# Transformer block: convolution mixing, attention and feed-forward layers in split fp32

A Trainium2 kernel in Tile, and a series of changes to it. Each change is traced through the code, then its result is given.

Each fp32 matrix product of the projections in `up_units` and `down_units` runs as three TensorE matmuls on high and low parts (`mm3`), accumulated in the eight `pspool` banks and evacuated by VectorE or ScalarE. A `Ticker` interleaves the phases: `after(n, fn)` traces `fn` n ticks later, so the tick arithmetic fixes the order in which instructions stand in the code. In attention, 160 steps (eight head pairs, 20 steps each) transpose probability tiles with `turn` and multiply them with `value` `VLAG` steps later, two ticks per step, while `feed` slips in units of the last value projection and of the output projection. Tiles come from `spool` (23 slots) and `hpool` (14 slots), and `l_dram`, `o_dram`, `q`, `k` and `v` pass through DRAM tiles. Dependencies between instructions are found from the order of the code, so a read traced before its write does not wait for that write.

## The inputs

The reference program's inputs, by name, type and shape:

~~~text
x: float32 [1, 1024, 1024]
even_norm_g: float32 [1, 1024]
even_w_in: float32 [1, 1024, 2048]
even_b_in: float32 [1, 2048]
even_v_ln_g: float32 [1, 512]
even_v_ln_b: float32 [1, 512]
even_w_s: float32 [1, 8, 128, 128]
even_b_s: float32 [1, 8, 128]
even_conv_w: float32 [1, 31, 512]
even_conv_b: float32 [1, 512]
even_conv_ln_g: float32 [1, 512]
even_conv_ln_b: float32 [1, 512]
even_w_out: float32 [1, 1024, 1024]
odd_norm_g: float32 [1, 1024]
odd_w_qkv: float32 [1, 1024, 3072]
odd_w_o: float32 [1, 1024, 1024]
ffn_norm_g: float32 [2, 1024]
ffn_w_up: float32 [2, 1024, 5632]
ffn_conv_w: float32 [2, 3, 5632]
ffn_conv_b: float32 [2, 5632]
ffn_w_down: float32 [2, 2816, 1024]
final_norm_g: float32 [1024]
~~~

## The kernel

This version passes the check below. Parts that the changes do not touch are left out, as marked.

~~~python
from collections import deque
from contextlib import ExitStack
import numpy as np
import concourse.bass as bass
import concourse.tile as tile
from concourse import mybir
from concourse.masks import make_identity
from concourse._compat import with_exitstack
F32 = mybir.dt.float32
F32R = mybir.dt.float32r
AF = mybir.ActivationFunctionType
ALU = mybir.AluOpType
P = 128
D = 1024
S = 1024
NT = S // P
KT = D // P
HALF = 512
DEPTH = 2
AW = 512
NC4 = AW // P
A_HEADS = 8
CONV_W = 31
HD = 64
D_FF = 2816
NPAIR = D_FF // P
EPS = 1e-6
NEG = -1e30
O_GROUPS = ((0, 1), (2, 3, 4), (5, 6, 7))
DMA_TAPS = (6, 10, 9, 7)
PE_TAPS = 12
PE_TAPS_AT = 2
DIAG_AT = 12
DMA_PACE = 3
DMA_STEPS = 8
NORM_POOL = 6
N_EXTRA = 4
N_EXTRA2 = 2
V_LAG = 9
V_LOW = 2
MIX_LAG = 8
W_AT = 6
W_DELAY = 6
U_AHEAD = 16
U_NEXT = 2
V_SLACK = 2.5
QKV_ORDER = (("v", 0), ("v", 1), ("kq", 0), ("kq", 1), ("kq", 2), ("kq", 3),
             ("kq", 4), ("kq", 5), ("kq", 6), ("kq", 7), ("v", 2), ("v", 3))
LEAD = 7
VLAG = 4
SET_AT = 11
O_PACE = 5
O_LAST_AT = 12
O_OPEN = 6
S_STEPS = ((3, 0, 0), (3, 1, 1), (2, 0, 4), (2, 1, 5), (0, 0, 7), (0, 1, 8), (1, 0, 8), (1, 1, 9))
LATE_SPLIT = 6
LATE_FIRST = 6
O_RATES = (0.25, 0.25, 0.3, 0.3, 0.3, 0.4, 0.4, 0.4)
H_TILES = 14
S_TILES = 23
NKP = NPAIR // 2
D_TAIL = 6
RAMP_AT = 56
W_SUMS_FROM = 4
W_SUMS_UP = 9
W_SUMS_AT = 20
START_AT = 8
N_PLAIN = 2
class Ticker:
# ... lines 70 to 73 left out
    def after(self, n, fn, late=0):
        self.due.setdefault(self.t + n, []).append((late, len(self.due), fn))
    def tick(self, n=1):
        for _ in range(n):
            self.t += 1
            for _, _, fn in sorted(self.due.pop(self.t, []), key=lambda e: e[0]):
                fn()
            for h in self.hooks:
                h()
    def until(self, cond):
        guard = 0
        while not cond():
            self.tick()
            guard += 1
            assert guard < 10000
# ... lines 89 to 105 left out
    def step(self, us):
        self.backlog = max(0.0, self.backlog - us)
@with_exitstack
def block_kernel(ctx, tc, io, out):
# ... lines 110 to 116 left out
    cpool = ctx.enter_context(tc.tile_pool(name="cpool", bufs=1))
    smpool = ctx.enter_context(tc.tile_pool(name="smpool", bufs=6))
    hpool = ctx.enter_context(tc.tile_pool(name="hpool", bufs=H_TILES))
    spool = ctx.enter_context(tc.tile_pool(name="spool", bufs=S_TILES))
    pspool = ctx.enter_context(
        tc.tile_pool(name="pspool", bufs=8, space=bass.MemoryType.PSUM))
    dpool = ctx.enter_context(
        tc.tile_pool(name="dpool", bufs=1, space=bass.MemoryType.DRAM))
    uid = [0]
    def nm(base):
        uid[0] += 1
        return f"{base}_{uid[0]}"
    def stile(shape=(P, D), dt=F32, name="s"):
        return spool.tile(list(shape), dt, tag="s", name=nm(name))
    def bank(name="ps"):
        return pspool.tile([P, HALF], F32, tag="ps", name=nm(name))
    def htile(shape=(P, 2, D), dt=F32R, name="h"):
        return hpool.tile(list(shape), dt, tag="h", name=nm(name))
    def hpair(shape, name):
        t = htile([P, 2, int(np.prod(shape[1:]))], name=name)
        if len(shape) == 2:
            return t[:, 0, :], t[:, 1, :]
        a, b = shape[1:]
        return tuple(t[:, z, :].rearrange("p (a b) -> p a b", a=a, b=b) for z in range(2))
    ident = cpool.tile([P, P], F32, tag="ident", name="ident")
    make_identity(nc, ident)
    mhalf = cpool.tile([P, 4], F32, tag="mhalf", name="mhalf")
    nc.gpsimd.memset(mhalf, -0.5)
    def param(key, shape, l=None):
        t = cpool.tile(list(shape), F32, tag=key, name=nm(key))
        nc.sync.dma_start(t, io[key] if l is None else io[key][l])
        return t
    def f32v(ap):
        return ap.bitcast(F32)
    def hi_of(hi, src):
        nc.scalar.copy(hi, src)
    def lo_of(lo, src, hi, eng=None):
        (eng or vec).tensor_tensor(lo, src, f32v(hi), op=ALU.subtract)
    def split(src, hi, lo, eng=None):
        hi_of(hi, src)
        lo_of(lo, src, hi, eng)
    class Weights:
        def __init__(self, groups):
# ... lines 160 to 166 left out
            self.lo_at = 1
        def fetch(self):
            if self.nf < len(self.items):
                raw = stile(name="wr")
                nc.sync.dma_start(raw, self.items[self.nf])
                self.nf += 1
                self.raws.append(raw)
        def split_next(self, now=False):
            if not self.raws:
                self.fetch()
# ... lines 177 to 180 left out
            hi_of(hi, raw)
            def low():
                lo_of(lo, raw, hi, self.lo_eng)
                self.fetch()
# ... lines 185 to 189 left out
        def take(self, spread, delay=0):
# ... lines 191 to 199 left out
            return ws
    def mm3(out_ap, st, mv, first, last):
        nc.tensor.matmul(out_ap, st[0], mv[0], start=first, stop=False)
        nc.tensor.matmul(out_ap, st[0], mv[1], start=False, stop=False)
        nc.tensor.matmul(out_ap, st[1], mv[0], start=False, stop=last)
    def col(i):
        return slice(i, i + 1)
    def inv_sqrt_seed(sm, v, y0):
        pool.tensor_tensor(sm[:, y0], sm[:, v], mhalf[:, :v.stop - v.start], op=ALU.pow)
# ... lines 209 to 217 left out
    def inv_sqrt(sm, v, y0, t, y):
        inv_sqrt_seed(sm, v, y0)
        inv_sqrt_newton(sm, v, y0, t, y)
    def load_gain(row):
        gb = stile(name="gb")
        nc.sync.dma_start(gb, io["norm_g"][row:row + 1, :].partition_broadcast(P))
        return gb
    def operand(name):
        return tuple(htile([P, 4, HALF], name=name + z) for z in "hl")
    class Normed:
        def __init__(self, raw=False, keep=None):
            self.blocks = {}
            self.done = [0, 0]
            self.raw = {} if raw else None
            self.keep = keep
        def block(self, t, b):
            if (t, b) not in self.blocks:
                self.blocks[(t, b)] = operand("hT")
            return self.blocks[(t, b)]
        def at(self, t):
            def pick(k, cs=slice(0, HALF)):
                hi, lo = self.block(t, k // 4)
                return hi[:, k % 4, cs], lo[:, k % 4, cs]
            return pick
        def wait(self, t):
            tk.until(lambda: self.done[t] == 4)
            return self.at(t)
# ... lines 245 to 247 left out
    def rms_start(x_t):
        xn = stile(name="xn")
        sm = smpool.tile([P, 8], F32, tag="sm", name=nm("sm"))
# ... lines 251 to 257 left out
        return xn, sm, mean, root
    def rms_scale(xn, sm, x_t, gb, on_pool):
        if on_pool:
            nc.scalar.activation(xn, x_t, AF.Copy, scale=sm[:, 4:5])
            pool.tensor_tensor(xn, xn, gb, op=ALU.mult)
        else:
            vec.scalar_tensor_tensor(xn, x_t, sm[:, 4:5], gb,
                                           op0=ALU.mult, op1=ALU.mult)
    def norm_tile(i, x_t, gb, hT, on_pool, start=False, more=0):
        st = {}
        extra = N_EXTRA + more if on_pool else N_EXTRA2
        def a():
            st["xn"], st["sm"], st["mean"], st["root"] = rms_start(x_t)
        def c():
            st["root"]()
            rms_scale(st["xn"], st["sm"], x_t, gb, on_pool)
        def d():
            st["ps"] = []
            for b in range(2):
                ps = bank("psn")
                for k in range(4):
                    ks = slice((4 * b + k) * P, (4 * b + k + 1) * P)
                    nc.tensor.transpose(ps[:, k * P:(k + 1) * P], st["xn"][:, ks], ident)
                st["ps"].append(ps)
# ... lines 282 to 307 left out
        after(5 + extra, e)
    def first_half(hT, ws, outs):
        for q in range(2):
            x = hT.wait_tile(2 * q + 1)
            cs = slice(q * 256, q * 256 + 256)
            for n, (wh, wl) in enumerate(ws):
                whv = wh.rearrange("p (k c) -> p k c", k=KT)
                wlv = wl.rearrange("p (k c) -> p k c", k=KT)
                if q == 0:
                    outs[(n, 0)] = bank("psu")
                for k in range(KT):
                    mm3(outs[(n, 0)][:, cs], (whv[:, k, :], wlv[:, k, :]),
                        x(k, cs), k == 0, k == KT - 1)
                    if k % 4 == 3:
                        yield
    def up_units(hT, ws, outs, done=None, early=False, halves=(0, 1)):
        if early:
            yield from first_half(hT, ws, outs)
            for n in range(len(ws)):
                after(1, lambda n=n: done(n, 0))
        for t in halves[1:] if early else halves:
            x = hT.wait(t)
            for n, (wh, wl) in enumerate(ws):
                whv = wh.rearrange("p (k c) -> p k c", k=KT)
                wlv = wl.rearrange("p (k c) -> p k c", k=KT)
                ps = bank("psu")
                outs[(n, t)] = ps
                for k in range(KT):
                    mm3(ps, (whv[:, k, :], wlv[:, k, :]), x(k), k == 0, k == KT - 1)
                    if k == KT - 1 and done is not None:
                        after(1, lambda n=n, t=t: done(n, t))
                    if k % 2 == 1:
                        yield
    def drive(gen):
        for _ in gen:
            tick()
    def down_units(acts, ws, xs, then=None, to=None, tiles=range(NT)):
        to = to or xs
        n = len(ws)
        for i in tiles:
            for t in range(2):
                sl = slice(t * HALF, (t + 1) * HALF)
                ps = bank("psd")
                for j in range(n):
                    ah, al = acts[j]
                    mm3(ps, (ah(i), al(i)), (ws[j][0][:, sl], ws[j][1][:, sl]),
                        j == 0, j == n - 1)
                    if j % 2 == 1 and j < n - 1:
                        yield
                after(1, lambda i=i, sl=sl, ps=ps: vec.tensor_tensor(
                    to[i][:, sl], ps, xs[i][:, sl], op=ALU.add))
                yield
            if then is not None:
                after(1, lambda i=i: then(i))
    def down_group(*args, **kw):
        drive(down_units(*args, **kw))
    def tok_view(hi, lo):
        return (lambda i: hi[:, i * P:(i + 1) * P], lambda i: lo[:, i * P:(i + 1) * P])
    def mix(x_src, hT, then, late):
# ... lines 367 to 370 left out
        sides = dpool.tile([NC4, P, S], F32, tag="sides", name="sides")
# ... lines 372 to 426 left out
                def add():
                    if start:
                        nc.gpsimd.dma_start(sides[c], t)
                    else:
                        nc.gpsimd.dma_start(sides[c][:, s:], t[:, :S - s], accum_op=ALU.add)
                    if not dma_todo[c]:
                        after(1, close)
# ... lines 434 to 464 left out
        for c in range(NC4):
            outs, st = {}, {}
            def done(n, t, c=c, outs=outs, st=st):
                if n != 1:
                    return
                sl = slice(t * HALF, (t + 1) * HALF)
                if t == 0:
                    st["sig"], st["h"] = stile(name="sig"), stile(name="h")
                nc.scalar.activation(st["sig"][:, sl], outs[(1, t)], AF.Sigmoid,
                                     bias=b_in[:, 12 + c:13 + c])
                vec.scalar_tensor_tensor(
                    st["h"][:, sl], outs[(0, t)], b_in[:, 8 + c:9 + c], st["sig"][:, sl],
                    op0=ALU.add, op1=ALU.mult)
                if t == 1:
                    queue_conv(c, st["h"])
# ... lines 480 to 488 left out
        def v_chain(i, ps):
            e = i % 2
            if e == 0:
                v_pair["t"] = stile([P, 2, AW], name="vn")
                v_pair["sm"] = smpool.tile([P, 32], F32, tag="sm2", name=nm("sm2"), bufs=3)
# ... lines 494 to 507 left out
            def c(e):
                y = zs[:, e, :]
                vec.scalar_tensor_tensor(y, y, sm[:, 12 + 2 * e:13 + 2 * e], vgb[:, 0, :],
                                         op0=ALU.subtract, op1=ALU.mult)
                vec.scalar_tensor_tensor(y, y, sm[:, 22 + e:23 + e], vgb[:, 1, :],
                                         op0=ALU.mult, op1=ALU.add)
            def d(e):
                for p4 in range(NC4):
                    hi_of(vhs[p4][0][:, i - 1 + e, :], zs[:, e, p4 * P:(p4 + 1) * P])
# ... lines 517 to 533 left out
        for i in range(NT):
            if i == PE_TAPS_AT:
                pe_taps()
            x = hT.wait(i // 4)
            cs = slice((i % 4) * P, (i % 4 + 1) * P)
            ps = bank("psv")
# ... lines 540 to 578 left out
            def d():
                st["pt"] = []
                for t in range(2):
                    pt = bank("pst")
                    for i in range(4):
                        nc.tensor.transpose(pt[:, i * P:(i + 1) * P],
                                            st["mixed"][:, 4 * t + i, :], ident)
                    st["pt"].append(pt)
# ... lines 587 to 599 left out
        for c in range(NC4):
            outs = {}
            def done(n, t, c=c, outs=outs):
                if t == 0:
                    us[c] = stile(name="u")
                sl = slice(t * HALF, (t + 1) * HALF)
                nc.scalar.activation(us[c][:, sl], outs[(0, t)], AF.Gelu_apprx_tanh,
                                     bias=b_in[:, c:c + 1])
                if t == 1:
                    mix_pair(c)
# ... lines 610 to 614 left out
        def yb_chain(t):
            yns = [None] * 4
            sm = smpool.tile([P, 48], F32, tag="sm4", name=nm("sm4"), bufs=1)
# ... lines 618 to 637 left out
            def rows(q):
                if q % 2 == 0:
                    st["yn"] = stile([P, 2, AW], name="yn")
                yns[q] = yn = st["yn"][:, q % 2, :]
                nc.scalar.activation(yn, st["ps"][q], AF.Identity,
                                     bias=sm[:, 32 + q:33 + q], scale=sm[:, 44 + q:45 + q])
# ... lines 644 to 690 left out
        def yb_view(c):
            def pick(part):
                return lambda i: ybs[(i // 4, c // 2)][part][
                    :, c % 2, (i % 4) * P:(i % 4 + 1) * P]
# ... lines 695 to 704 left out
    class DownOperands:
        A = {"a11": 0, "a12": 1, "a22": 2, "s2": 3, "s3": 4, "s4": 5, "s1": 6}
        B = {"t1": 0, "t3": 1, "t4": 2, "t2": 3}
        def __init__(self, l):
            self.a = dpool.tile([NKP, 7, P, HALF], F32, tag=f"act{l}", name=f"act{l}")
            self.t = dpool.tile([NKP, 4, P, HALF], F32, tag=f"wt{l}", name=f"wt{l}")
            self.w = io["w_down"][l]
            self.rows, self.raw = {}, {}
        def put(self, j, y):
            n = j // 2
            if j % 2 == 0:
                self.rows[n] = y
                nc.sync.dma_start(self.a[n, 0], y[:, 0:HALF])
                return
            a1, a2 = (t.rearrange("p (z c) -> p z c", z=2) for t in (self.rows.pop(n), y))
            self.store(self.a, n, 1, a2)
            def sums():
                pool.tensor_tensor(a2[:, 1, :], a1[:, 1, :], a2[:, 1, :], op=ALU.add)
                pool.tensor_tensor(a1[:, 1, :], a1[:, 0, :], a1[:, 1, :], op=ALU.subtract)
                pool.tensor_tensor(a1[:, 0, :], a2[:, 1, :], a1[:, 0, :], op=ALU.subtract)
                pool.tensor_tensor(a2[:, 0, :], a2[:, 0, :], a1[:, 0, :], op=ALU.subtract)
                after(1, lambda: (self.store(self.a, n, 3, a1), self.store(self.a, n, 5, a2)))
            after(4, sums)
        def store(self, dst, n, z, t):
            nc.sync.dma_start(dst[n, z:z + 2].rearrange("z p c -> p z c"), t)
# ... lines 730 to 742 left out
        def load(self, a, b, n):
# ... lines 744 to 751 left out
            return t
    def up_phase(n_pairs, src, consumer, each=lambda j: None):
        raws = {}
        first = [[] for _ in range(N_PLAIN)]
        def fetch(j):
            if j < n_pairs:
                raws[j] = (stile(name="wr"), stile(name="wr"))
                for n, w in enumerate(src(j)):
                    nc.sync.dma_start(raws[j][n], w)
        def view(part):
            return part.rearrange("p (k c) -> p k c", k=4)
        def first_part(j):
# ... lines 764 to 778 left out
        def split_s(src, shape=(P, 2, HALF)):
# ... lines 780 to 782 left out
            return hi, lo
        def plan(j, lead, early=0):
            if j >= n_pairs:
                return
# ... lines 787 to 813 left out
            after(lead + 9, s4_parts)
        def product(ps, a, b, first, last):
            (ah, al), (bh, bl) = a, b
            ah, al = view(ah), view(al)
# ... lines 818 to 842 left out
        class Pair:
            def __init__(self, j, hT):
                self.hT, self.o, self.cv, self.sn = hT, prep[j], consumer(j), {}
            def part(self, key, e):
                return self.o[key][0][:, e, :], self.o[key][1][:, e, :]
            def snap(self, key):
# ... lines 849 to 885 left out
        def run(hT):
# ... lines 887 to 896 left out
            for j in range(N_PLAIN):
                gens.append(plain(j, hT))
                for _ in range(8):
                    next(gens[j])
                    tick()
            hT.wait(1)
            as_they_come()
            tk.hooks.remove(as_they_come)
# ... lines 905 to 924 left out
    def ffn_up(l, acts):
        fcw = param("fcw", [P, 2 * NPAIR, 3], l)
        fcb = param("fcb", [P, 2 * NPAIR], l)
        def base(y, c, m, sl):
            nc.scalar.activation(y[:, sl], c, AF.Identity, bias=fcb[:, m:m + 1],
                                 scale=fcw[:, m, 2:3])
        def taps(y, c, before, m, sl):
            for tap in (1, 0):
                s = 2 - tap
# ... lines 934 to 943 left out
        class Conv:
            def __init__(self, j):
                self.j, self.y, self.c, self.n = j, {}, {}, 0
            def put(self, n, t, c):
                if n not in self.y:
                    self.y[n] = stile(name="y")
                m = self.j + n * NPAIR
                self.c[(n, t)] = c
                base(self.y[n], c, m, halves[t])
                taps(self.y[n], c, self.c.get((n, 0)) if t else None, m, halves[t])
                self.n += 1
                if n == 0 and t == 1:
                    after(3, lambda: nc.scalar.activation(self.y[0], self.y[0], AF.Silu))
                if self.n == 4:
                    after(6, self.gate)
# ... lines 959 to 961 left out
        def src(j):
            return [io["w_up"][l, j + n * NPAIR].rearrange("p k c -> p (k c)")
                    for n in range(2)]
# ... lines 965 to 970 left out
    def ffn_down(l, acts, x_src, tails, then, late):
# ... lines 972 to 979 left out
        todo_f, todo_p = deque(steps), deque(steps)
        def part(q, n):
            raw = raws.pop((q, n)).rearrange("p z c -> p (z c)")
            if (q, n) in steps[-2:]:
                hi, lo = stile(dt=F32R, name="abh"), stile(dt=F32R, name="abl")
            else:
                hi, lo = hpair([P, D], "ab")
            hi_of(hi, raw)
            after(1, lambda: lo_of(lo, raw, hi))
            ops[(q, n)] = (hi, lo)
        def ahead(n_f, n_p, done):
            while todo_f and len(steps) - len(todo_f) < done + n_f:
                q, n = todo_f.popleft()
# ... lines 993 to 1002 left out
        side.update({(1, 2 + 3 * i): (last_sums, W_SUMS_UP + i)
                     for i in range(NKP - W_SUMS_UP)})
        def one(q, n, i, ps, first, last):
            hi, lo = ops[(q, n)]
            c = slice(i * P, (i + 1) * P)
# ... lines 1008 to 1010 left out
        def add(i, ps, blocks):
            for p, h in blocks:
                x = xs[4 * p + i][:, h * HALF:(h + 1) * HALF]
                vec.tensor_tensor(x, ps, x, op=ALU.add)
# ... lines 1015 to 1021 left out
        for q, (_, _, name, new, blocks) in enumerate(prods):
# ... lines 1023 to 1029 left out
            for m, (n, i) in enumerate(order):
# ... lines 1031 to 1046 left out
                if n == NKP - 1:
                    after(1, lambda i=i, ps=ps, to=blocks: add(i, ps, to))
                    if q in early:
                        after(2 + 3 * i, lambda t=early[q] + i: f.early(t, 1))
                    if q == 5:
                        after(3 + 3 * i, lambda i=i: f(i))
# ... lines 1053 to 1055 left out
    class Attention:
        def __init__(self):
            def dram(name, shape):
                return dpool.tile(list(shape), F32, tag=name, name=name)
            self.k, self.q, self.v = (dram(z + "_dram", [KT, 2, P, S]) for z in "kqv")
            self.l_dram = dram("l_dram", [KT, 16, P])
            self.o_dram = dram("o_dram", [KT, P, S])
            self.sets = {}
            self.late_ready = False
            def src(j):
                kind, n = QKV_ORDER[j]
                ms = (KT + n, n) if kind == "kq" else (2 * KT + 2 * n, 2 * KT + 2 * n + 1)
                return [io["w_qkv"][m].rearrange("p k c -> p (k c)") for m in ms]
            def each(j):
                if j == N_PLAIN:
                    self.cos, self.sin = (stile(name=k) for k in ("cos", "sin"))
                    nc.sync.dma_start(self.cos, io["cos"])
                    nc.sync.dma_start(self.sin, io["sin"])
                if j == len(QKV_ORDER) - 2:
                    self.mask = stile(name="mask")
                    nc.sync.dma_start(self.mask, io["mask"])
                    after(SET_AT, lambda: self.load_set(0))
                    after(2, self.late_weights)
            self.start, self.products = up_phase(len(QKV_ORDER) - 1, src, self.heads, each)
            self.src = src
        def project(self, hT):
            self.hT = hT
            self.tails = self.products(hT)
        def late_weights(self):
            self.late_w = []
            def one(src):
                raw = stile(name="wr")
                nc.sync.dma_start(raw, src)
                def parts():
                    hi, lo = stile(dt=F32R, name="wh"), stile(dt=F32R, name="wl")
                    hi_of(hi, raw)
                    after(1, lambda: lo_of(lo, raw, hi))
                    self.late_w.append((hi, lo))
                after(4, parts)
            for n, w in enumerate(self.src(len(QKV_ORDER) - 1)):
                after(1 + 2 * n, lambda w=w: one(w))
        def late_block(self):
            raw = htile([P, 4, HALF], F32, "hr")
            nc.sync.dma_start(raw, self.hT.keep.rearrange("i p c -> p i c"))
            def parts():
                hi, lo = self.hT.blocks[(1, 0)] = operand("hT")
                v = raw.rearrange("p i (k t) -> p k i t", k=4)
                hv, lv = (z.rearrange("p k (i t) -> p k i t", i=4) for z in (hi, lo))
                def low():
                    for k in range(4):
                        lo_of(lv[:, k], v[:, k], hv[:, k])
                    self.late_ready = True
                for k in range(4):
                    hi_of(hv[:, k], v[:, k])
                after(1, low)
            after(LATE_SPLIT, parts)
        def late_units(self):
            j = len(QKV_ORDER) - 1
            outs, cv = {}, self.heads(j)
            for t in range(2):
                while t and not self.late_ready:
                    yield "wait"
                yield from up_units(self.hT, self.late_w, outs,
                                    lambda n, t: cv.put(n, t, outs[(n, t)]), halves=(t,))
        def heads(self, j):
            kind, m = QKV_ORDER[j]
            raw, seen = {}, [0, 0]
            att = self
            class Take:
                def put(self, n, t, c):
                    if not seen[n]:
                        raw[n] = stile(name="r" + kind)
                    nc.scalar.copy(raw[n][:, t * HALF:(t + 1) * HALF], c)
                    seen[n] += 1
                    if seen[n] == 2:
                        if kind == "kq":
                            att.rotate(raw[n], (att.q if n else att.k)[m])
                        else:
                            att.turn_v(raw[n], 2 * m + n)
            return Take()
# ... lines 1136 to 1146 left out
            def add():
                vec.tensor_tensor(raw, raw, st["sw"], op=ALU.add)
# ... lines 1149 to 1154 left out
            def store():
                for z in range(2):
                    nc.sync.dma_start(dst[z], f32v(st["hl"[z]]))
# ... lines 1158 to 1179 left out
            def store():
                for e in range(2):
                    nc.sync.dma_start(self.v[hp, e],
                                      f32v(v2[e].rearrange("p t c -> p (t c)")))
            after(2, lambda: half(0))
            after(4, lambda: half(1))
        def load_set(self, hp):
            if hp >= KT:
                return
            st = {}
            def load(t, z, src):
                nc.sync.dma_start(f32v(t[z * HD:(z + 1) * HD, :, :]),
                                  src.rearrange("(e p) s -> p e s", e=2))
            def first():
                st["q1"], st["k"] = htile([P, 2, S], name="q"), htile([P, 2, S], name="k")
                for z in range(2):
                    load(st["q1"], z, self.q[hp, 0])
                for z in range(2):
                    load(st["k"], z, self.k[hp, z])
            def second():
                q2, v = htile([P, 2, S], name="q"), htile([P, 2, S], name="v")
                for z in range(2):
                    load(q2, z, self.q[hp, 1])
                nc.sync.dma_start(f32v(v), self.v[hp].rearrange("e p s -> p e s"))
                self.sets[hp] = (st["k"], (st["q1"], q2),
                                 v.rearrange("p e (t c) -> p e t c", c=P))
            first()
            after(2, second)
        def run(self, x_dram, then, late):
# ... lines 1209 to 1211 left out
            def scores(hp, e, qi, p):
                n = P * (qi + 1)
                if hp not in lsum:
                    lsum[hp] = smpool.tile([P, 16], F32, tag="lsum", name=nm("lsum"), bufs=2)
                sm = smpool.tile([P, 8], F32, tag="sma", name=nm("sma"))
# ... lines 1217 to 1220 left out
                for a, w in ((0, min(n, cut)), (cut, n - cut)):
# ... lines 1222 to 1225 left out
                    for z in range(2):
                        nc.tensor.matmul(ps[:, :ws], qs[z], k[:, a:a + ws],
                                         start=z == 0, stop=z == 1)
                    pss.append((a, w, ps))
                def top():
                    for a, w, ps in pss:
                        vec.tensor_tensor_reduce(
# ... lines 1233 to 1236 left out
                            accum_out=sm[:, 0:1] if a == 0 else sm[:, 1:2])
                def ex():
                    c = e * 8 + qi
                    m = 0 if n <= HALF else 1
                    nc.scalar.activation(p, p, AF.Exp, bias=sm[:, m:m + 1], scale=-1.0,
                                         accum_out=lsum[hp][:, c:c + 1])
                after(1, top, 1)
                after(5, ex, 2)
            JORDER = (3, 2, 0, 1)
            steps = [(hp, e, j, g) for hp in range(KT) for e in range(2) for j in JORDER
                     for g in range(j + 1)]
            s_at = {}
            for head in range(2 * KT):
                for j, odd, at in S_STEPS:
                    s_at.setdefault(10 * head + at - LEAD, []).append(
                        (head // 2, head % 2, j, odd))
            ptiles = {}
            def do_scores(hp, e, j, odd):
                n0, n1 = P * (2 * j + 1), P * (2 * j + 2)
                if not odd:
                    if n0 + n1 <= S:
                        t = stile(name="p")
                        ptiles[(hp, e, j)] = (t[:, :n0], t[:, n0:n0 + n1])
                    else:
                        ptiles[(hp, e, j)] = (stile(name="p")[:, :n0], None)
                elif ptiles[(hp, e, j)][1] is None:
                    ptiles[(hp, e, j)] = (ptiles[(hp, e, j)][0], stile(name="p")[:, :n1])
                scores(hp, e, 2 * j + odd, ptiles[(hp, e, j)][odd])
            diag = deque()
            def diag_tiles():
                for _ in range(VLAG):
                    tt = stile([P, 2, HALF], F32R, name="ttd")
                    pool.memset(f32v(tt[:, :, 0:P]), 0.0)
# ... lines 1270 to 1273 left out
            def turn(hp, e, j, g):
# ... lines 1275 to 1277 left out
                if g == j:
                    tt = diag[0]
                    diag.rotate(-1)
                else:
                    tt = stile([P, 2, HALF], F32R, name="tt")
                tts[(hp, e, j, g)] = tt
                c = 0
                for n, kb in enumerate(key_order(j, g)):
                    ks = slice(kb * P, (kb + 1) * P)
                    if kb == last:
                        c = P
                    else:
                        nc.tensor.transpose(pt[:, 256 * n:256 * n + P], pa[:, ks], ident)
                    nc.tensor.transpose(pt[:, 256 * n + P:256 * n + 256], pb[:, ks], ident)
                after(1, lambda: hi_of(tt[:, 0, c:], pt[:, c:]))
                after(3, lambda: lo_of(tt[:, 1, c:], pt[:, c:], tt[:, 0, c:]))
            def key_order(j, g):
                return (2 * g + 1, 2 * g) if g == j else (2 * g, 2 * g + 1)
            def value(hp, e, j, g):
                v2 = sets[hp][2][:, e]
                half = j // 2
                new = j in (3, 0) and g == 0
                if new:
                    pos[0] = bank("po")
                po = pos[0]
                c = slice((j % 2) * 256, (j % 2) * 256 + 256)
                tt = tts.pop((hp, e, j, g))
                last = 2 * j + 1
                for n, kb in enumerate(key_order(j, g)):
                    for z in range(2):
                        nc.tensor.matmul(po[:, c], v2[:, kb, :],
# ... lines 1309 to 1322 left out
            def finish_pair(hp):
                o, o2 = outs_o.pop(hp)
                eng = vec if hp == KT - 1 else pool
                ls = lsum[hp]
                st = {}
# ... lines 1328 to 1330 left out
                def b():
                    st["ps"] = bank("psl")
                    nc.tensor.transpose(st["ps"][0:16, 0:P], ls, ident)
                def c():
                    st["row"] = smpool.tile([16, P], F32, tag="lrow", name=nm("lrow"), bufs=1)
                    nc.scalar.copy(st["row"], st["ps"][0:16, 0:P])
                    nc.scalar.dma_start(l_dram[hp], st["row"])
                def d():
                    st["r"] = r = stile(name="r")
                    for e in range(2):
                        src = l_dram[hp, 8 * e:8 * e + 8, :].rearrange("a b -> (a b)")
                        nc.sync.dma_start(r[e * HD:(e + 1) * HD, :], src.partition_broadcast(HD))
                def f():
                    eng.tensor_tensor(o, o, st["r"], op=ALU.mult)
                    if hp < KT - 1:
                        nc.sync.dma_start(o_dram[hp], o)
                        if hp == O_GROUPS[0][-1]:
                            after(4, lambda: group(O_GROUPS[0]))
                    else:
                        o_split(hp, o)
                after(1, a)
                after(4, b)
                after(5, c)
                after(9, d)
                after(15, f)
            o_acts, w_o, xgs = {}, {}, {}
            def o_split(hp, o):
                oh, ol = hpair([P, S], "o")
                split(o, oh, ol, pool if hp < KT - 1 else None)
                after(3 if hp < KT - 1 else 1,
                      lambda: o_acts.update({hp: tok_view(oh, ol)}))
            def fetch(hp, w):
                t = stile(name="wr" if w else "ot")
                nc.sync.dma_start(t, io["w_o"][hp * P:(hp + 1) * P, :] if w else o_dram[hp])
                def parts():
                    if not w:
                        o_split(hp, t)
                        return
                    hi, lo = hpair([P, D], "w")
                    hi_of(hi, t)
                    after(1, lambda: lo_of(lo, t, hi))
                    after(2, lambda: w_o.update({hp: (hi, lo)}))
                after(12, parts)
            def group(ks):
                for m, (k, w) in enumerate((k, w) for k in ks for w in (True, False)):
                    after(1 + O_PACE * m, lambda k=k, w=w: fetch(k, w))
                if ks[0] != O_GROUPS[-1][0]:
                    xs_first(ks, O_PACE * (2 * len(ks) - 1))
            def xs_first(ks, n):
                xs = xgs[ks[0]] = {}
                for i in range(2):
                    after(n + 2 + i, lambda i=i: x_load(xs, i))
            def ready(ks):
                return all(k in o_acts and k in w_o for k in ks) and 1 in xgs[ks[0]]
            def x_load(xs, i):
                xs[i] = stile(name="x")
                nc.sync.dma_start(xs[i], x_dram[i * P:(i + 1) * P, :])
            def units():
                yield from self.late_units()
                for n, ks in enumerate(O_GROUPS[:-1]):
                    while ks[0] not in xgs or not ready(ks):
                        yield "wait"
                    xs = xgs[ks[0]]
                    def store(i, xs=xs):
                        nc.sync.dma_start(x_dram[i * P:(i + 1) * P, :], xs.pop(i))
                    for i in range(NT):
                        if i + 2 < NT:
                            x_load(xs, i + 2)
                        yield from down_units([o_acts[k] for k in ks], [w_o[k] for k in ks],
                                              xs, store, tiles=[i])
                    if n < len(O_GROUPS) - 2:
                        after(1, lambda n=n: group(O_GROUPS[n + 1]))
                    else:
                        after(1, lambda: fetch(KT - 1, True))
                        xs_first(O_GROUPS[-1], 1)
            fill = units()
            state = {"done": 0, "want": 0.0, "end": False}
            def feed(n):
                state["want"] += n
                while state["done"] < state["want"] and not state["end"]:
                    got = next(fill, "end")
                    if got == "end":
                        state["end"] = True
                    elif got == "wait":
                        state["want"] = state["done"]
                        break
                    state["done"] += 1
            diag_tiles()
            while self.tails:
                self.tails.popleft()()
            self.late_block()
            for _ in range(LATE_FIRST):
                feed(1)
                tick()
            for gi in range(-LEAD, 0):
                for a in s_at.get(gi, ()):
                    do_scores(*a)
                feed(1)
                tick(2)
            for gi, step in enumerate(steps):
                hp = step[0]
                if gi == len(steps) - O_LAST_AT:
                    group(O_GROUPS[-1][:-1])
                if gi % 20 == 0:
                    after(2 * VLAG + 2, lambda hp=hp: self.load_set(hp + 1))
                for a in s_at.get(gi, ()):
                    do_scores(*a)
                feed(O_RATES[hp] / 2)
                tick()
                turn(*step)
                feed(O_RATES[hp] / 2)
                if gi >= VLAG:
                    value(*steps[gi - VLAG])
                tick()
            for step in steps[-VLAG:]:
                feed(1)
                tick(2)
                value(*step)
            while not state["end"]:
                feed(1)
                tick()
            ks = O_GROUPS[-1]
            xn = xgs[ks[0]]
            n = len(ks) - 1
            tk.until(lambda: ready(ks[:n]))
            x_load(xn, 2)
            banks = [(i, t) for i in range(NT) for t in range(2)]
            ps = {}
            def part(b, js):
                i, t = b
                sl = slice(t * HALF, (t + 1) * HALF)
                if b not in ps:
                    ps[b] = bank("psd")
                for j in js:
                    (ah, al), w = o_acts[ks[j]], w_o[ks[j]]
                    mm3(ps[b], (ah(i), al(i)), [z[:, sl] for z in w], j == 0, j == n)
                    if j % 2 == 1 or j == n:
                        tick()
            for b in banks[:O_OPEN]:
                part(b, range(n))
            tk.until(lambda: ready(ks))
            late()
            f = then(xn)
            for m, b in enumerate(banks):
                i, t = b
                if t == 0 and i + 3 < NT:
                    x_load(xn, i + 3)
                part(b, (n,) if m < O_OPEN else range(n + 1))
                def add(b=b):
                    x = xn[b[0]][:, b[1] * HALF:(b[1] + 1) * HALF]
                    vec.tensor_tensor(x, ps[b], x, op=ALU.add)
                after(1, add)
                if t:
                    after(1, lambda i=i: f(i))
            return xn
    def rows(w, ks):
        return [w[k * P:(k + 1) * P, :] for k in ks]
    def mix_groups():
        w_in = [io["w_in"][m].rearrange("p k c -> p (k c)") for m in range(16)]
        g = [[w_in[8 + c], w_in[12 + c]] for c in range(NC4)]
        g += [[io["w_v"][k] for k in range(4)]]
        g += [[w_in[c]] for c in range(NC4)]
        return g + [rows(io["w_out"], ks) for ks in ((0, 1), (2, 3), (4, 5, 6, 7))]
    gain_row = {"mix": 0, "attn": 1, "ffn0": 2, "ffn1": 3}
    x_drams = {ph: dpool.tile([S, D], F32, tag=f"x_{ph}", name=f"x_{ph}")
               for ph in ("ffn0", "attn", "ffn1")}
    def norm_into(ph):
        gb = load_gain(gain_row[ph])
        hT = Normed(True, dpool.tile([4, P, HALF], F32, tag="keep", name="keep")
                    if ph == "attn" else None)
        def then(xs):
            def f(i):
                norm_tile(i, xs[i], gb, hT, i < NORM_POOL, more=2 * (ph == "ffn1"))
                nc.sync.dma_start(x_drams[ph][i * P:(i + 1) * P, :], xs[i])
            return f
        return hT, then
    def final(xs):
        gb = load_gain(4)
        st = {}
        def square(i, h):
            if i not in st:
                st[i] = stile(name="xn"), smpool.tile([P, 8], F32, tag="smf",
# ... lines 1513 to 1520 left out
        def f(i):
            xn, sm = st[i]
            x_t = xs[i]
            def mean():
                vec.scalar_tensor_tensor(sm[:, 1:2], sm[:, 0:1], 1.0 / D, sm[:, 6:7],
                                         op0=ALU.mult, op1=ALU.add)
                inv_sqrt_seed(sm, col(1), col(2))
            def fin():
                inv_sqrt_newton(sm, col(1), col(2), col(3), col(4))
                for t in range(2):
                    sl = slice(t * HALF, (t + 1) * HALF)
                    vec.scalar_tensor_tensor(xn[:, sl], x_t[:, sl], sm[:, 4:5], gb[:, sl],
                                             op0=ALU.mult, op1=ALU.mult)
                    nc.sync.dma_start(out[i * P:(i + 1) * P, sl], xn[:, sl])
            square(i, 0)
            after(1, mean, 1)
            after(2, fin, 1)
# ... lines 1538 to 1565 left out
        def __init__(self, ph):
            self.ph = ph
        def then(self, xs):
            self.hT, mk = norm_into(self.ph)
            return mk(xs)
# ... lines 1571 to 1611 left out
    def chan(v):
        return v.reshape(-1, P).T
# ... lines 1614 to 1638 left out
def kernel(**inputs):
# ... lines 1640 to 1645 left out
    for name, a in named.items():
        a = np.ascontiguousarray(a)
        arrays[f"in_{name}_dram"] = a
        io[name] = nc.dram_tensor(f"in_{name}_dram", a.shape, mybir.dt.from_np(a.dtype),
                                  kind="ExternalInput").ap()
    out = nc.dram_tensor("out_0_dram", (S, D), F32, kind="ExternalOutput").ap()
# ... lines 1652 to 1656 left out
~~~

## The check

Each version is built for the chip and then run in the instruction-level simulator with its race detector on. The run must end, and the outputs must be finite and agree with the reference within bounds. A version can fail by a data race (a PSUM bank conflict among them), a semaphore race, a deadlock, NaN or inf, wrong values, a read of memory that it has not written, or a refusal by the build. The simulator fills memory that was never written with NaN and refuses most reads of bytes that still belong to an earlier tile. Tile gives a tile its slot at its first write; tiles of one tag take their slots in the order in which the code first writes them, while other ready work may be reordered; a deadlock over slots is found when the kernel is built.

## Change 1, to the kernel above

~~~diff
--- before.py
+++ after.py
@@ -1334,7 +1334,7 @@
                 def c():
                     st["row"] = smpool.tile([16, P], F32, tag="lrow", name=nm("lrow"), bufs=1)
                     nc.scalar.copy(st["row"], st["ps"][0:16, 0:P])
-                    nc.scalar.dma_start(l_dram[hp], st["row"])
+                    nc.sync.dma_start(l_dram[hp], st["row"])
                 def d():
                     st["r"] = r = stile(name="r")
                     for e in range(2):
@@ -1351,9 +1351,9 @@
                 after(1, a)
                 after(4, b)
                 after(5, c)
-                after(9, d)
-                after(15, f)
-            o_acts, w_o, xgs = {}, {}, {}
+                after(6, d)
+                after(13, f)
+            o_acts, w_o = {}, {}
             def o_split(hp, o):
                 oh, ol = hpair([P, S], "o")
                 split(o, oh, ol, pool if hp < KT - 1 else None)
@@ -1374,23 +1374,19 @@
             def group(ks):
                 for m, (k, w) in enumerate((k, w) for k in ks for w in (True, False)):
                     after(1 + O_PACE * m, lambda k=k, w=w: fetch(k, w))
-                if ks[0] != O_GROUPS[-1][0]:
-                    xs_first(ks, O_PACE * (2 * len(ks) - 1))
-            def xs_first(ks, n):
-                xs = xgs[ks[0]] = {}
-                for i in range(2):
-                    after(n + 2 + i, lambda i=i: x_load(xs, i))
             def ready(ks):
-                return all(k in o_acts and k in w_o for k in ks) and 1 in xgs[ks[0]]
+                return all(k in o_acts and k in w_o for k in ks)
             def x_load(xs, i):
                 xs[i] = stile(name="x")
                 nc.sync.dma_start(xs[i], x_dram[i * P:(i + 1) * P, :])
             def units():
                 yield from self.late_units()
                 for n, ks in enumerate(O_GROUPS[:-1]):
-                    while ks[0] not in xgs or not ready(ks):
+                    while not ready(ks):
                         yield "wait"
-                    xs = xgs[ks[0]]
+                    xs = {}
+                    for i in range(2):
+                        x_load(xs, i)
                     def store(i, xs=xs):
                         nc.sync.dma_start(x_dram[i * P:(i + 1) * P, :], xs.pop(i))
                     for i in range(NT):
@@ -1402,7 +1398,6 @@
                         after(1, lambda n=n: group(O_GROUPS[n + 1]))
                     else:
                         after(1, lambda: fetch(KT - 1, True))
-                        xs_first(O_GROUPS[-1], 1)
             fill = units()
             state = {"done": 0, "want": 0.0, "end": False}
             def feed(n):
@@ -1449,11 +1444,12 @@
             while not state["end"]:
                 feed(1)
                 tick()
+            xn = {}
+            for i in range(3):
+                x_load(xn, i)
             ks = O_GROUPS[-1]
-            xn = xgs[ks[0]]
             n = len(ks) - 1
             tk.until(lambda: ready(ks[:n]))
-            x_load(xn, 2)
             banks = [(i, t) for i in range(NT) for t in range(2)]
             ps = {}
             def part(b, js):
~~~

The change moves the `l_dram` store to the sync queue, brings `d` and `f` in `finish_pair` forward, and replaces the `xgs` prefetch with `x_load` calls at the point of use. Two things are to be checked: whether `d` reads `l_dram[hp]` only after `c` has stored it, and whether the `x` tiles get `spool` slots without waiting on tiles freed only by later work.

`c` runs five ticks after `finish_pair` and `d` six, so the copy and `nc.sync.dma_start(l_dram[hp], st["row"])` are traced before both loads. `l_dram` is a tracked DRAM tile, so the loads wait for the store's completion semaphore. That wait orders them; the shared queue would not, as the Trainium skill's page "DMA: Bandwidth & Descriptors" states. `f`, at tick 13, reads `st["r"]` seven ticks after `d`.

`spool` has `S_TILES = 23`. At most seven `p` tiles are unread: two each for j = 3 and 2, one each for 0 and 1, and one of the next head. Three off-diagonal `tt`, four `ttd` and `mask` make 15. `units` holds four `x` tiles, since `x_load(xs, i + 2)` precedes the store of tile i - 1. `o` with `o2` or `r` adds two: 21.

After step 148 the fetches of pairs 5 and 6 add at most three, with `p` down to six: 23. The `xn` loads follow the last `value`, when `p`, `tt` and `ttd` have no reader left. Each `x` finds a slot released by earlier code.

Verdict: it passes the check.

Result: the version passed the check.

## Change 2, on top of change 1

~~~diff
--- before.py
+++ after.py
@@ -46,13 +46,9 @@
 V_SLACK = 2.5
 QKV_ORDER = (("v", 0), ("v", 1), ("kq", 0), ("kq", 1), ("kq", 2), ("kq", 3),
              ("kq", 4), ("kq", 5), ("kq", 6), ("kq", 7), ("v", 2), ("v", 3))
-LEAD = 7
-VLAG = 4
+LEAD = 6
+VLAG = 3
 SET_AT = 11
-O_PACE = 5
-O_LAST_AT = 12
-O_OPEN = 6
-S_STEPS = ((3, 0, 0), (3, 1, 1), (2, 0, 4), (2, 1, 5), (0, 0, 7), (0, 1, 8), (1, 0, 8), (1, 1, 9))
 LATE_SPLIT = 6
 LATE_FIRST = 6
 O_RATES = (0.25, 0.25, 0.3, 0.3, 0.3, 0.4, 0.4, 0.4)
@@ -1112,11 +1108,8 @@
         def late_units(self):
             j = len(QKV_ORDER) - 1
             outs, cv = {}, self.heads(j)
-            for t in range(2):
-                while t and not self.late_ready:
-                    yield "wait"
-                yield from up_units(self.hT, self.late_w, outs,
-                                    lambda n, t: cv.put(n, t, outs[(n, t)]), halves=(t,))
+            yield from up_units(self.hT, self.late_w, outs,
+                                lambda n, t: cv.put(n, t, outs[(n, t)]))
         def heads(self, j):
             kind, m = QKV_ORDER[j]
             raw, seen = {}, [0, 0]
@@ -1241,15 +1234,17 @@
                     nc.scalar.activation(p, p, AF.Exp, bias=sm[:, m:m + 1], scale=-1.0,
                                          accum_out=lsum[hp][:, c:c + 1])
                 after(1, top, 1)
-                after(5, ex, 2)
+                after(2, ex, 2)
             JORDER = (3, 2, 0, 1)
             steps = [(hp, e, j, g) for hp in range(KT) for e in range(2) for j in JORDER
                      for g in range(j + 1)]
+            first = {}
+            for gi, (hp, e, j, g) in enumerate(steps):
+                first.setdefault((hp, e, j), gi)
             s_at = {}
-            for head in range(2 * KT):
-                for j, odd, at in S_STEPS:
-                    s_at.setdefault(10 * head + at - LEAD, []).append(
-                        (head // 2, head % 2, j, odd))
+            for (hp, e, j), gi in first.items():
+                s_at.setdefault(gi - LEAD, []).append((hp, e, j, 0))
+                s_at.setdefault(gi - LEAD + 1, []).append((hp, e, j, 1))
             ptiles = {}
             def do_scores(hp, e, j, odd):
                 n0, n1 = P * (2 * j + 1), P * (2 * j + 2)
@@ -1290,7 +1285,7 @@
                         nc.tensor.transpose(pt[:, 256 * n:256 * n + P], pa[:, ks], ident)
                     nc.tensor.transpose(pt[:, 256 * n + P:256 * n + 256], pb[:, ks], ident)
                 after(1, lambda: hi_of(tt[:, 0, c:], pt[:, c:]))
-                after(3, lambda: lo_of(tt[:, 1, c:], pt[:, c:], tt[:, 0, c:]))
+                after(2, lambda: lo_of(tt[:, 1, c:], pt[:, c:], tt[:, 0, c:]))
             def key_order(j, g):
                 return (2 * g + 1, 2 * g) if g == j else (2 * g, 2 * g + 1)
             def value(hp, e, j, g):
@@ -1345,7 +1340,7 @@
                     if hp < KT - 1:
                         nc.sync.dma_start(o_dram[hp], o)
                         if hp == O_GROUPS[0][-1]:
-                            after(4, lambda: group(O_GROUPS[0]))
+                            after(4, lambda: group(0))
                     else:
                         o_split(hp, o)
                 after(1, a)
@@ -1369,11 +1364,13 @@
                     hi, lo = hpair([P, D], "w")
                     hi_of(hi, t)
                     after(1, lambda: lo_of(lo, t, hi))
-                    after(2, lambda: w_o.update({hp: (hi, lo)}))
-                after(12, parts)
-            def group(ks):
-                for m, (k, w) in enumerate((k, w) for k in ks for w in (True, False)):
-                    after(1 + O_PACE * m, lambda k=k, w=w: fetch(k, w))
+                    w_o[hp] = (hi, lo)
+                after(6, parts)
+            def group(n, pace=3):
+                todo = [(k, w) for k in O_GROUPS[n] for w in (True, False)
+                        if w or k < KT - 1]
+                for m, (k, w) in enumerate(todo):
+                    after(1 + pace * m, lambda k=k, w=w: fetch(k, w))
             def ready(ks):
                 return all(k in o_acts and k in w_o for k in ks)
             def x_load(xs, i):
@@ -1394,10 +1391,7 @@
                             x_load(xs, i + 2)
                         yield from down_units([o_acts[k] for k in ks], [w_o[k] for k in ks],
                                               xs, store, tiles=[i])
-                    if n < len(O_GROUPS) - 2:
-                        after(1, lambda n=n: group(O_GROUPS[n + 1]))
-                    else:
-                        after(1, lambda: fetch(KT - 1, True))
+                    after(1, lambda n=n: group(n + 1, 3 if n else 2))
             fill = units()
             state = {"done": 0, "want": 0.0, "end": False}
             def feed(n):
@@ -1424,8 +1418,6 @@
                 tick(2)
             for gi, step in enumerate(steps):
                 hp = step[0]
-                if gi == len(steps) - O_LAST_AT:
-                    group(O_GROUPS[-1][:-1])
                 if gi % 20 == 0:
                     after(2 * VLAG + 2, lambda hp=hp: self.load_set(hp + 1))
                 for a in s_at.get(gi, ()):
@@ -1448,36 +1440,13 @@
             for i in range(3):
                 x_load(xn, i)
             ks = O_GROUPS[-1]
-            n = len(ks) - 1
-            tk.until(lambda: ready(ks[:n]))
-            banks = [(i, t) for i in range(NT) for t in range(2)]
-            ps = {}
-            def part(b, js):
-                i, t = b
-                sl = slice(t * HALF, (t + 1) * HALF)
-                if b not in ps:
-                    ps[b] = bank("psd")
-                for j in js:
-                    (ah, al), w = o_acts[ks[j]], w_o[ks[j]]
-                    mm3(ps[b], (ah(i), al(i)), [z[:, sl] for z in w], j == 0, j == n)
-                    if j % 2 == 1 or j == n:
-                        tick()
-            for b in banks[:O_OPEN]:
-                part(b, range(n))
             tk.until(lambda: ready(ks))
             late()
             f = then(xn)
-            for m, b in enumerate(banks):
-                i, t = b
-                if t == 0 and i + 3 < NT:
+            for i in range(NT):
+                if i + 3 < NT:
                     x_load(xn, i + 3)
-                part(b, (n,) if m < O_OPEN else range(n + 1))
-                def add(b=b):
-                    x = xn[b[0]][:, b[1] * HALF:(b[1] + 1) * HALF]
-                    vec.tensor_tensor(x, ps[b], x, op=ALU.add)
-                after(1, add)
-                if t:
-                    after(1, lambda i=i: f(i))
+                down_group([o_acts[k] for k in ks], [w_o[k] for k in ks], xn, f, tiles=[i])
             return xn
     def rows(w, ks):
         return [w[k * P:(k + 1) * P, :] for k in ks]
~~~

The change shortens several attention lags, derives score steps from `first`, regroups the output-projection fetches, and removes the `late_ready` wait and split final accumulation. Two things are to be checked: whether each `lo` published in `w_o` is written before `mm3` reads it, and whether `late_units` reads `blocks[(1, 0)]` only after `late_block` has written both its parts.

`w_o[hp] = (hi, lo)` is set in the tick of `hi_of`; `lo_of` follows one tick later. From each `group` call, group 0 publishes `w_o[1]` at tick 13, writes its `lo` at 14 and sets `o_acts[1]` at 19. Group 1, at pace 2, has 15, 16 and 20 for pair 4. `ready` needs the last `o_acts`, so `lo` comes first.

In group 2, `w_o[7]` and `o_acts[6]` both appear at 19, and pair 7's `lo` at 20. Even if `tk.until` leaves at 19, `down_units` takes pairs 5 and 6 first; then `if j % 2 == 1 and j < n - 1:` yields and `drive` ticks. `lo_of` is traced before the `mm3` on `ws[2]`.

Counted from `late_block`, `parts` traces `hi_of` at tick 6 and `low` runs at 7. Half 0 takes eight units: two weight pairs, one yield per two k. Six go at ticks 0 to 5, and the `tick(2)` loop puts units 7, 8 and 9 at 6, 8 and 10. Unit 9 is the first to look up `blocks[(1, 0)]`, three ticks after `low`.

Verdict: it passes the check.

Result: the version passed the check.

## Change 3, on top of change 1

~~~diff
--- before.py
+++ after.py
@@ -50,7 +50,7 @@
 VLAG = 4
 SET_AT = 11
 O_PACE = 5
-O_LAST_AT = 12
+O_LAST_AT = 18
 O_OPEN = 6
 S_STEPS = ((3, 0, 0), (3, 1, 1), (2, 0, 4), (2, 1, 5), (0, 0, 7), (0, 1, 8), (1, 0, 8), (1, 1, 9))
 LATE_SPLIT = 6
~~~

The change raises `O_LAST_AT` from 12 to 18, so the fetches for head pairs 5 and 6 are scheduled six steps earlier. Two things are to be checked: whether `f` of `finish_pair(6)` stores `o_dram[6]` before `fetch(6, False)` reads it, and whether `hpool` can hold the operands of pairs 5 and 6 beside those still in use.

Count ticks from the start of the loop over `steps`, two per step. Pair 6 ends at step 139, and with `VLAG = 4` its last `value` is called in step 143 after that step's first tick, at tick 287. `f` multiplies the finished `o` 13 ticks after `finish_pair`, so it is due at tick 300 or later.

`group(O_GROUPS[-1][:-1])` now runs at step 160 - 18 = 142, tick 284. `fetch(6, False)` is entry m = 3, due 1 + 5 * 3 = 16 ticks on: tick 300. Should both fall on tick 300, they have equal `late`, and `sorted` keeps the order of entry: the fetch was entered at 284, `f` at 287 or later. So the load from `o_dram[6]` is traced before any store to it and has no writer to wait for.

In `hpool`, pairs 5 and 6 take four tiles beside six for pairs 2 to 4 and four for pair 7's set, which is the 14 of `H_TILES`; pair 6's set has its last reader at tick 287, before the first split at 297. The slots suffice, but the load of `o_dram[6]` delivers never-written NaN.

Verdict: it produces NaN or inf.

Result: the version produced NaN or inf.

~~~text
NonfiniteError: o_dram_7542 has 131072 nan elements, 100%
~~~

## Change 4, on top of change 2

~~~diff
--- before.py
+++ after.py
@@ -321,7 +321,7 @@
             yield from first_half(hT, ws, outs)
             for n in range(len(ws)):
                 after(1, lambda n=n: done(n, 0))
-        for t in halves[1:] if early else halves:
+        for t in range(1 if early else 0, 2):
             x = hT.wait(t)
             for n, (wh, wl) in enumerate(ws):
                 whv = wh.rearrange("p (k c) -> p k c", k=KT)
@@ -1057,7 +1057,6 @@
             self.l_dram = dram("l_dram", [KT, 16, P])
             self.o_dram = dram("o_dram", [KT, P, S])
             self.sets = {}
-            self.late_ready = False
             def src(j):
                 kind, n = QKV_ORDER[j]
                 ms = (KT + n, n) if kind == "kq" else (2 * KT + 2 * n, 2 * KT + 2 * n + 1)
@@ -1097,13 +1096,9 @@
                 hi, lo = self.hT.blocks[(1, 0)] = operand("hT")
                 v = raw.rearrange("p i (k t) -> p k i t", k=4)
                 hv, lv = (z.rearrange("p k (i t) -> p k i t", i=4) for z in (hi, lo))
-                def low():
-                    for k in range(4):
-                        lo_of(lv[:, k], v[:, k], hv[:, k])
-                    self.late_ready = True
                 for k in range(4):
-                    hi_of(hv[:, k], v[:, k])
-                after(1, low)
+                    after(2 * k + 1, lambda k=k: hi_of(hv[:, k], v[:, k]))
+                    after(2 * k + 2, lambda k=k: lo_of(lv[:, k], v[:, k], hv[:, k]))
             after(LATE_SPLIT, parts)
         def late_units(self):
             j = len(QKV_ORDER) - 1
~~~

The change makes `up_units` ignore `halves`, deletes `late_ready`, and spreads the `hi_of` and `lo_of` calls of `late_block` over eight ticks. Two things are to be checked: whether every slice `k` of `blocks[(1, 0)]` has both parts written before `late_units` issues the `mm3` that reads it, and whether every caller of `up_units` still gets exactly the halves it needs.

Count ticks from `late_block`. `parts` runs at tick 6 and now schedules `hi_of` for slice k at 6 + 2k + 1 and `lo_of` at 6 + 2k + 2. Slices 0 to 3 get their high part at 7, 9, 11 and 13, and their low part at 8, 10, 12 and 14.

`up_units` covers two k per unit, so half 0 of two weight pairs is eight units. Six go at ticks 0 to 5 in the `LATE_FIRST` loop; the next loop, with `tick(2)`, puts units 7 to 10 at ticks 6, 8, 10 and 12. Unit 9 reads slices 0 and 1, complete at tick 10. Unit 10 reads slices 2 and 3 at tick 12, but `hi_of` of slice 3 is traced only at 13. Its `mm3` has no earlier writer to wait for and reads bytes of `hi` that still belong to the slot's previous tile.

For the callers, `late_units` already passes no `halves`, and `range(1 if early else 0, 2)` gives what the default `(0, 1)` gave. The fault lies in slice 3 alone, and a chip would multiply stale data there.

Verdict: it reads memory that it has not written, or goes out of bounds.

Result: the version read memory that it had not written, or went out of bounds.

~~~text
RuntimeError: Attempt to read data for sbuf tensor hTh_1363_9664 (id: 1051) accessed memory that's potentially conflicting with
  - t3h_1106_8125 (line 130, id: 839)
~~~
